# A change to a kernel

A Trainium2 kernel in Tile. Each change is traced through the code before it is run; then its result is given, and at the end why.

## The inputs

From the reference program:

~~~python
D_MODEL = 1024
BATCH = 1
SEQ = 2048
DEPTH = 1
DEC_BATCH = 8
DEC_SEQ = 16
PAST_LEN = 2048
CHUNK = 64
MIX_WIDTH = D_MODEL
M_WIDTH = MIX_WIDTH // 2
S_WIDTH = MIX_WIDTH - M_WIDTH
M_HEADS = 4
M_DK = M_WIDTH // M_HEADS
M_DV = M_DK
S_GROUPS = 4
CONV_W = 3
D_FF = 4 * D_MODEL
N_MOD = 6
EPS = 1e-6
OFF_Q = 0
OFF_K = OFF_Q + M_WIDTH
OFF_V = OFF_K + M_WIDTH
OFF_O = OFF_V + M_WIDTH
OFF_I = OFF_O + M_WIDTH
OFF_F = OFF_I + M_HEADS
OFF_B = OFF_F + M_HEADS
OFF_C = OFF_B + S_WIDTH
OFF_X = OFF_C + S_WIDTH
N_IN = OFF_X + S_WIDTH
kernel_name = "hybrid_mlstm_shortconv_streaming_step"
_drawn_inputs = setup_inputs
def setup_inputs(seed: int = 0) -> dict:
    key = jax.random.key(seed)
    ks = jax.random.split(key, 20)
    d = D_MODEL
    def nrm(k, shape, s):
        return s * jax.random.normal(k, shape, jnp.float32)
    b_in = nrm(ks[12], (DEPTH, N_IN), 0.02).at[:, OFF_F:OFF_B].add(jnp.linspace(3.0, 6.0, M_HEADS))
    return {
        "x_prompt": nrm(ks[0], (BATCH, SEQ, d), 1.0),
        "x_sample": nrm(ks[1], (DEC_BATCH, DEC_SEQ, d), 1.0),
        "c_prompt": nrm(ks[2], (BATCH, d), 1.0),
        "c_sample": nrm(ks[3], (DEC_BATCH, d), 1.0),
        "state_C": nrm(ks[4], (DEPTH, DEC_BATCH, M_HEADS, M_DK, M_DV), 0.1),
        "state_n": nrm(ks[5], (DEPTH, DEC_BATCH, M_HEADS, M_DK), 0.1),
        "state_m": nrm(ks[6], (DEPTH, DEC_BATCH, M_HEADS), 0.5),
        "state_conv": nrm(ks[7], (DEPTH, DEC_BATCH, CONV_W - 1, S_WIDTH), 1.0),
        "w_ada": nrm(ks[8], (DEPTH, d, N_MOD * d), 0.5 * d ** -0.5),
        "b_ada": nrm(ks[9], (DEPTH, N_MOD * d), 0.02),
        "g_norm1": 1.0 + nrm(ks[10], (DEPTH, d), 0.02),
        "w_in": nrm(ks[11], (DEPTH, d, N_IN), d ** -0.5),
        "b_in": b_in,
        "conv_w": nrm(ks[13], (DEPTH, CONV_W, S_WIDTH), CONV_W ** -0.5),
        "g_mix_out": 1.0 + nrm(ks[14], (DEPTH, MIX_WIDTH), 0.02),
        "w_out": nrm(ks[15], (DEPTH, MIX_WIDTH, d), MIX_WIDTH ** -0.5),
        "g_norm2": 1.0 + nrm(ks[16], (DEPTH, d), 0.02),
        "w_up": nrm(ks[17], (DEPTH, d, D_FF), d ** -0.5),
        "w_down": nrm(ks[18], (DEPTH, D_FF, d), D_FF ** -0.5),
        "g_final": 1.0 + nrm(ks[19], (d,), 0.02),
    }
def setup_inputs(seed=0):
    import zlib
    import numpy as np
    out = dict(_drawn_inputs(seed))
    spreads = {}
    factors = {'g_mix_out': 21.699, 'g_norm2': 6.222, 'g_final': 7.906}
    for name, (base, spread) in spreads.items():
        noise = np.random.default_rng([zlib.crc32(name.encode()), seed]).standard_normal(out[name].shape)
        drawn = base * np.exp(spread * noise) if base else spread * noise
        out[name] = __import__('jax').numpy.asarray(drawn.astype(out[name].dtype))
    for name, factor in factors.items():
        out[name] = (out[name] * factor).astype(out[name].dtype)
    return out
~~~

## The kernel

This version passes the check below. Parts that the changes do not touch are left out, as marked.

~~~python
from contextlib import ExitStack, nullcontext
import numpy as np
import concourse.bass as bass
import concourse.tile as tile
from concourse import mybir
from concourse._compat import with_exitstack
F32 = mybir.dt.float32
F32R = mybir.dt.float32r
AF = mybir.ActivationFunctionType
ALU = mybir.AluOpType
ADD, SUB, MUL, MAX, MIN = ALU.add, ALU.subtract, ALU.mult, ALU.max, ALU.min
D = 1024
KT = 8
H = 4
NB = 8
TS = 16
EPS = 1e-6
NTOK = 2048
BLOCKS = [(0, 384, False), (384, 256, True), (640, 384, False), (1024, 384, False),
          (1408, 384, False), (1792, 384, False)]
HALVES = [(0, 364), (364, 364), (728, 364), (1092, 364), (1456, 360), (1816, 360)]
HN = 364
# ... lines 23 to 27 left out
QUAD = ((0, 0), (0, 1), (1, 1), (1, 0))
# ... lines 29 to 37 left out
def tile_hybrid(ctx: ExitStack, tc: tile.TileContext, xT, cst, early, rows_in, vgb, wada,
                wq, wk, wo, wvg, wbcx, wout, wup, wdown, cn_in, conv_in,
# ... lines 40 to 44 left out
    dram = ctx.enter_context(tc.tile_pool(name="dram", bufs=1, space=DRAM))
    acc5 = const.tile([128, 384], F32, name="acc5")
    pA = ctx.enter_context(ExitStack())
    wraw = pA.enter_context(tc.tile_pool(name="wraw", bufs=4))
    wsp = pA.enter_context(tc.tile_pool(name="wsp", bufs=3))
    nrm = pA.enter_context(tc.tile_pool(name="nrm", bufs=1))
    psm = pA.enter_context(tc.tile_pool(name="psm", bufs=NAT, space=PSUM))
# ... lines 52 to 60 left out
    W = {}
    def wload(key, src, shape, eng):
        n = int(np.prod(shape))
        raw = wraw.tile([128, 1040], F32, name="wraw", tag="wraw")
        nc.sync.dma_start(raw[:, :n], src)
        hi = wsp.tile([128, 1040], F32R, name="whi", tag="whi")
        lo = wsp.tile([128, 1040], F32R, name="wlo", tag="wlo")
        act.activation(hi[:, :n], raw[:, :n], AF.Copy)
        ins = eng.tensor_tensor(lo[:, :n], raw[:, :n], hi[:, :n].bitcast(F32), SUB).ins
        W[key] = tuple(z[:, :n].rearrange("p (a b) -> p a b", a=shape[0]) for z in (hi, lo))
        return ins
    sched = []
    def load(key, src, shape, eng=dve):
        sched.append(("load", (key, src, shape, eng)))
    def run(fn, *args):
        sched.append(("run", (fn, args)))
    def emit(ahead):
        loads = [e[1] for e in sched if e[0] == "load"]
        done = 0
        def fetch(upto):
            nonlocal done
            while done < min(upto, len(loads)):
                key, src, shape, eng = loads[done]
                if shape is None:
                    ada_load(*src)
                elif done < 3:
                    wload(key, src, shape, eng)
                else:
                    with tc.high_priority():
                        wload(key, src, shape, eng)
# ... lines 91 to 100 left out
    def mm3(out, lh, rh, first, last):
        pe.matmul(out, lh[0], rh[0], start=first, stop=False)
        pe.matmul(out, lh[0], rh[1], start=False, stop=False)
        pe.matmul(out, lh[1], rh[0], start=False, stop=last)
    def newton(out, v, y0, t, z=None, first=True):
        if first:
            dve.tensor_tensor(t, y0, y0, MUL)
        dve.scalar_tensor_tensor(t, t, -0.5, v, MUL, MUL)
        dve.scalar_tensor_tensor(out, t, 1.5, y0 if z is None else z, ADD, MUL)
    epst = const.tile([128, 1], F32, name="epst")
    dve.memset(epst, EPS)
    def rstd_parts(ps, n, scale):
        v = nrm.tile([128, 384], F32, name="rv", tag="rv")[:, :n]
        y0 = nrm.tile([128, 384], F32, name="ry", tag="ry")[:, :n]
        t = nrm.tile([128, 384], F32, name="rt", tag="rt")[:, :n]
        act.activation(y0, ps, AF.Ln, scale=scale, bias=epst)
        dve.tensor_scalar(v, ps, scale, EPS, MUL, ADD)
        act.activation(y0, y0, AF.Exp, scale=-0.5)
        act.activation(t, y0, AF.Square)
        return v, y0, t
    def sq_split(sq, n):
        hi = nrm.tile([128, 384], F32R, name="sqhi", tag="rt")[:, :n]
        lo = nrm.tile([128, 384], F32R, name="sqlo", tag="rv")[:, :n]
        act.activation(hi, sq, AF.Copy)
        dve.tensor_tensor(lo, sq, hi.bitcast(F32), SUB)
        return hi, lo
    def colsum(hl, n):
        ps = psm.tile([128, 512], F32, name="rms", tag="at")[:, :n]
        pe.matmul(ps, onesr, hl[0], start=True, stop=False)
        pe.matmul(ps, onesr, hl[1], start=False, stop=True)
        return ps
    def sq_add(acc, xk, first, n, eng=pool):
        if first:
            act.activation(acc, xk, AF.Square)
        else:
            sq = nrm.tile([128, 384], F32, name="sq", tag="sq", bufs=2)[:, :n]
            act.activation(sq, xk, AF.Square)
            eng.tensor_tensor(acc, acc, sq, ADD)
    def sumsq(xt, n, eng=pool, keep=False):
        acc = acc5[:, :n] if keep else nrm.tile([128, 384], F32, name="sacc", tag="sacc")[:, :n]
        for k in range(KT):
            sq_add(acc, xt[:, k, :n], k == 0, n, eng)
        return acc
    def rms_from(acc, n, out, split=False):
# ... lines 145 to 149 left out
        v, y0, t = rstd_parts(ps, n, 1.0 / D)
        newton(out, v, y0, t, first=False)
    def rtile(n):
        return nrm.tile([128, 384], F32, name="rbca", tag="rbca")[:, :n]
    def modulate(xt, r, c0, c1, npr, vA, vB, hi, lo, on_act=False):
        n = c1 - c0
        np_ = min(c1, npr) - c0
        for k in range(KT):
# ... lines 158 to 161 left out
            elif np_ > 0:
# ... lines 163 to 167 left out
            act.activation(hi[:, k, c0:c1], t, AF.Copy)
            dve.tensor_tensor(lo[:, k, c0:c1], t, hi[:, k, c0:c1].bitcast(F32), SUB)
# ... lines 170 to 179 left out
    pa = pA.enter_context(tc.tile_pool(name="pa", bufs=1))
    ctx.enter_context(tc.manual_schedule(engines={mybir.EngineType.PE}))
    x1s = [dram.tile([128, KT * n], F32, name=f"x1s{i}") for i, (_, n, _) in enumerate(BLOCKS)]
    x1r = [dram.tile([128, n], F32, name=f"x1r{i}") for i, (_, n, _) in enumerate(BLOCKS)]
    def seg(t0, n):
        return slice(KT * t0, KT * (t0 + n))
    def load_x(i):
        t0, n, _ = BLOCKS[i]
# ... lines 188 to 210 left out
    def ada_load(grp, s, raw=None):
        if raw is None:
            raw = pa.tile([128, 1032], F32, name="araw", tag=("araw", "cs0", "cs1")[s % 3])[:, :1024]
        nc.sync.dma_start(raw, wada[grp * 16 + s])
        W["ada", grp, s] = raw
    def ada_step(grp, s):
# ... lines 217 to 219 left out
        raw = W["ada", grp, s]
        for j in range(4):
            pe.matmul(adaps[half][32 * j:32 * j + 32], scs[:, k, :], raw[:, j * 256:j * 256 + 256],
                      start=(k == 0), stop=(k == KT - 1), tile_position=(0, 32 * j))
    def ada_end(grp, half):
# ... lines 225 to 233 left out
        for v2 in range(2):
            v = grp * 2 + v2
            src = pt[:, :, 64 * v2:64 * v2 + 64].rearrange("p b (j x) -> p j b x", j=2)[:, :, :, 0:9]
            dve.tensor_tensor(modT[:, v, ks].rearrange("p (j b) r -> p j b r", j=2), src,
# ... lines 238 to 263 left out
    def mod1(i, cuts):
        t0, n, smp = BLOCKS[i]
        npr = n - 128 if smp else n
        hi = pa.tile([128, KT, 384], F32R, name="hhi", tag="hhi")
        lo = pa.tile([128, KT, 384], F32R, name="hlo", tag="hlo")
        hcur[i] = (hi, lo)
        for c0, c1 in zip(cuts, cuts[1:]):
            modulate(xs[i], hcur["r", i], c0, c1, npr, 1, 0, hi, lo, i == 2)
    def mmtile(n):
        return psm.tile([128, 512], F32, name="mm", tag="mm", bufs=NMM)[:, :n]
    def proj(h, key, n, ps=None, k0=0, k1=KT, order=tuple(range(KT))):
        w = W[key]
# ... lines 276 to 281 left out
    def plan_block(i):
# ... lines 283 to 299 left out
        def begin_s():
            if smp:
                Z["cs"] = {}
                css = [pa.tile([128, 1032], F32, name="cs", tag=nm) for nm in ("araw", "cs0", "cs1")]
                css.append(xfull[i][:, 2048:3080])
                for hh in range(H):
                    cs = css[hh].rearrange("p (b e) -> p b e", b=NB)
                    with tc.issue_after(state["mark"]):
# ... lines 308 to 313 left out
        def vg(half, t, kks=(0, 1), tag="mm"):
# ... lines 315 to 318 left out
            sl = slice(t * 128, t * 128 + 128)
            for kk in kks:
                w = W["vg", i, half, kk]
                for k in range(4 * kk, 4 * kk + 4):
                    mm3(ps[:, :260], (h[0][:, k, sl], h[1][:, k, sl]), (w[0][:, k % 4], w[1][:, k % 4]),
# ... lines 324 to 331 left out
        def gates1():
# ... lines 333 to 339 left out
            dve.scalar_tensor_tensor(Z["lf"], fg, 0.0, e1, MIN, SUB)
        def gates2():
# ... lines 342 to 357 left out
            if smp:
                for b in range(NB):
                    sl = slice(npr + TS * b, npr + TS * b + TS)
                    dve.tensor_tensor_scan(M[:, sl], LF[:, sl], LI[:, sl], sm[:, b:b + 1], ADD, MAX)
# ... lines 362 to 366 left out
            dve.tensor_tensor(A, LI, Bc, SUB)
            dve.tensor_tensor(NM, Bc, M[:, :n], SUB)
            for c in range(npr // 128):
                sl = slice(c * 128, c * 128 + 128)
                mp = mprev if c == 0 else M[:, c * 128 - 1:c * 128]
                dve.tensor_scalar(NG[:, sl], NM[:, sl], mp, None, ADD)
# ... lines 373 to 386 left out
        def gates3():
            pt = psm.tile([128, 3, 3, 4], F32, name="pt", tag="at")
            for t in range(nt):
                sl = slice(t * 128, t * 128 + 128)
                pe.transpose(pt[:, t, 0, :], Z["A"][:, sl], ident[:4, :4])
                pe.transpose(pt[:, t, 1, :], Z["M"][:, sl], ident[:4, :4])
# ... lines 393 to 403 left out
        def qproj(hh):
            ps = proj(Z["h"], ("q", i, hh), n)
            Z["am"] = act.activation(Z["qT"][:, hh, :n], ps, AF.Identity, bias=bch[:, 0, hh:hh + 1]).ins
# ... lines 407 to 413 left out
        def hd_pre(c):
            if c:
                with tc.issue_after(Z["mark"]):
                    return hd_pre_(c)
            hd_pre_(c)
        def hd_pre_(c):
            sl = slice(c * 128, c * 128 + 128)
            smpc = c * 128 >= npr
            bc = pa.tile([128, 2, H, 128], F32, name="bc", tag="bc", bufs=2)
            for w in range(2):
                src = Z["scr"][:, w, sl]
                nc.gpsimd.dma_start(bc[:, w], src.unsqueeze(0).to_broadcast([128, 4, 128]))
# ... lines 426 to 428 left out
            Z["hd", c] = dict(X=X, gb=bc[:, 1], sl=sl, smpc=smpc)
            if c:
                hd_exp(c)
        def hd_exp(c):
            X, gb = Z["hd", c]["X"], Z["hd", c]["gb"]
            with tc.issue_after(Z["am"]):
# ... lines 435 to 437 left out
        def hd_s(c):
            Y = Z["hd", c]
            sl, kT, qT = Y["sl"], Z["kT"], Z["qT"]
            Y["qg"] = pa.tile([128, H, 128], F32, name="qg", tag="qg")
            Z["mark"] = state["mark"] = pool.tensor_tensor(Y["qg"], qT[:, :, sl], Y["gb"], MUL).ins
            pkt = psm.tile([128, H, 128], F32, name="pkt", tag="at")
            for hh in range(H):
                pe.transpose(pkt[:, hh], kT[:, hh, sl], ident)
            pS = psm.tile([128, H, 128], F32, name="pS", tag="at")
            for hh in range(H):
                pe.matmul(pS[:, hh], kT[:, hh, sl], qT[:, hh, sl], start=True, stop=True)
# ... lines 449 to 454 left out
            if Y["smpc"]:
                Y["km"] = []
                for e in range(2):
                    km = (kT, qT)[e][:, :, 256:384]
                    pool.tensor_tensor(km, kw, bmask[:, e:e + 1].unsqueeze(2).to_broadcast([128, H, 128]), MUL)
                    Y["km"].append(km)
# ... lines 461 to 470 left out
        def hd_num_(c, heads):
            Y = Z["hd", c]
            smpc, qg, sW = Y["smpc"], Y["qg"], Y["sW"]
            for hh in heads:
                pr, j = hh // 2, hh % 2
                if j == 0:
                    Y["pn"].append(psm.tile([128, 2, 129], F32, name="pn", tag="at"))
# ... lines 478 to 484 left out
                if smpc:
                    for e in range(2):
                        for p in range(4):
                            sl = slice(32 * p, 32 * p + 32)
                            pe.matmul(pn[sl, j], qz[:, e, sl], Z["cs"][hh][:, 2 * p + e],
# ... lines 490 to 494 left out
                hp = slice(2 * pr, 2 * pr + 2)
                den, ssq, hn = Y["den"], Y["ssq"], Y["hn"]
                dve.tensor_tensor(den[:, hp], pn[:, :, 128], Z["cols"][:, c, 1, hp], MAX)
                dve.scalar_tensor_tensor(den[:, hp], pn[:, :, 128], -1.0, den[:, hp], MUL, MAX)
                act.activation(hn[:, hp], pn[:, :, 0:128], AF.Copy)
                for h2 in (2 * pr, 2 * pr + 1):
                    act.activation(sW[:, h2], hn[:, h2], AF.Square, accum_out=ssq[:, h2:h2 + 1])
        def hd_norm_(c):
            Y = Z["hd", c]
# ... lines 504 to 517 left out
        def hd_upd(c, heads, q=0):
            Y = Z["hd", c]
            kw, gb = Y["kw"], Y["gb"]
            if Y["smpc"]:
                hh, cs = heads[0], Z["cs"][heads[0]]
                for b0 in (4 * q, 4 * q + 2):
                    pu = psm.tile([128, 2, 129], F32, name="pu", tag="at")
                    sl = slice(16 * b0, 16 * b0 + 32)
                    for j in range(2):
                        pe.matmul(pu[:, j], Y["km"][j][sl, hh], Z["vext"][sl, c, hh], start=True, stop=True,
# ... lines 528 to 546 left out
        def hd_out(c):
            Y = Z["hd", c]
            sl = Y["sl"]
# ... lines 550 to 553 left out
            dve.tensor_tensor(val, ph, Z["sig"][:, :, sl], MUL)
            act.activation(Z["mhi"][:, 0:4, sl], val, AF.Copy)
            pool.tensor_tensor(Z["mlo"][:, 0:4, sl], val, Z["mhi"][:, 0:4, sl].bitcast(F32), SUB)
        def cx(g):
            ps = proj(Z["h"], ("x", i, g), n)
            Z["xv"] = pa.tile([128, 384], F32, name="xv", tag="xv")[:, :n]
            Z["am"] = act.activation(Z["xv"], ps, AF.Identity, bias=bch[:, 5, g:g + 1]).ins
        def cc(g):
# ... lines 562 to 571 left out
            if smp:
                us = pa.tile([128, NB, TS + 2], F32, name="us", tag="us")
                dve.tensor_copy(us[:, :, 0:2], Z["cvs"][:, g])
                dve.scalar_tensor_tensor(us[:, :, 2:TS + 2], ps[:, npr:n].rearrange("p (b s) -> p b s", b=NB),
                                         bch[:, 4, g:g + 1],
                                         xv[:, npr:n].rearrange("p (b s) -> p b s", b=NB), ADD, MUL)
                nc.sync.dma_start(sconv_o[:, g], us[:, :, TS:TS + 2])
                ys = yc[:, npr:n].rearrange("p (b s) -> p b s", b=NB)
                dve.tensor_scalar(ys, us[:, :, 0:TS], convw[:, g, 0:1], None, MUL)
                for j in (1, 2):
                    dve.scalar_tensor_tensor(ys, us[:, :, j:j + TS], convw[:, g, j:j + 1], ys, MUL, ADD)
# ... lines 583 to 585 left out
        def cb_(g):
# ... lines 587 to 589 left out
            sq = nrm.tile([128, 384], F32, name="csq", tag="sq", bufs=2)[:, :n]
            act.activation(sq, yb, AF.Square)
            Z["yb"], Z["csq"] = yb, sq_split(sq, n)
# ... lines 593 to 598 left out
        def cend_(g):
            yb = Z["yb"]
            p2 = colsum(Z["csq"], n)
            v, y0, t = rstd_parts(p2, n, 1.0 / 128)
            dve.scalar_tensor_tensor(yb, yb, gmix[:, 4 + g:5 + g], y0, MUL, MUL)
            newton(yb, v, y0, t, yb, first=False)
            ia = act.activation(Z["mhi"][:, 4 + g, :n], yb, AF.Copy)
            iv = (dve if g == 3 else pool).tensor_tensor(Z["mlo"][:, 4 + g, :n], yb, Z["mhi"][:, 4 + g, :n].bitcast(F32), SUB)
            Z["last"] = (ia.ins, iv.ins)
        def mod1_after():
            with tc.issue_after(Z["last"][0]), tc.issue_after(Z["last"][1]):
                mod1(i + 1, [0, BLOCKS[i + 1][1]])
        def stats1_after():
            with tc.issue_after(Z["am"]):
# ... lines 613 to 624 left out
        def at(pos, fn, *a):
            sides.setdefault(pos, []).append((fn, a))
# ... lines 627 to 652 left out
        late = []
# ... lines 654 to 663 left out
        else:
# ... lines 665 to 674 left out
            for hh in range(4):
                for q in range(2):
                    if hh < 2:
                        at(s0 + 10 + 2 * hh + q, hd_upd, 1, [hh], q)
                    else:
                        late.append((hd_upd, 1, [hh], q))
# ... lines 681 to 690 left out
        if i == 0:
            run(warm)
            order = [0, 8, 1, 9, 2, 10, 11, 3, 12, 13, 14, 15, None, 4, 5]
            for s in order:
                if s is None:
                    run(first_mod, 1)
                elif s < 8:
                    run(vg, s % 2, s // 2, (0,), "at" if s % 2 else "mm")
                else:
                    run(ada_step, 0, s)
            load(("vg", 0, 1, 1), wvg[3], (4, 260))
            for half in range(2):
                for t in range(nt):
                    unit(vg, half, t, (1,))
        else:
            for half in range(2):
                for kk in range(2):
                    load(("vg", i, half, kk), wvg[half * 2 + kk], (4, 260))
                for t in range(nt):
                    unit(vg, half, t)
        for ch in "k0 q0 k1 q1 o0 k2 q2 k3 q3 o1 o2 o3".split():
            wt, fn = dict(k=(wk, kproj), q=(wq, qproj), o=(wo, oproj))[ch[0]]
            load((ch[0], i, int(ch[1])), wt[int(ch[1])], (KT, 128))
            unit(fn, int(ch[1]))
        for g in range(4):
            for nm, off, fn in (("x", 2, cx), ("c", 1, cc), ("b", 0, cb)):
                load((nm, i, g), wbcx[3 * g + off], (KT, 128), pool if nm == "c" else dve)
                unit(fn, g)
        load(("w", i, 0), wout[0], (KT, 128))
        run(outp, 0, 0, 7)
        run(cend, 3)
        load(("w", i, 1), wout[1], (KT, 128))
        run(outp, 1, 0, 7)
        load(("w", i, 2), wout[2], (KT, 128))
        run(outp, 2, 0, 2)
        run(outp, 0, 7, 8)
        run(outp, 1, 7, 8)
        run(outp, 2, 2, 8)
        if not last:
            run(mod1_after)
        for c in range(3, KT):
            load(("w", i, c), wout[c], (KT, 128), pool if c % 3 == 2 else dve)
            run(outp, c, 0, 8)
            if late:
                run(*late.pop(0))
        run(fin)
    def stats2_end(i):
        t0, n, _ = BLOCKS[i]
        r = rtile(n)
        rms_from(hcur["acc2", i], n, r)
        nc.sync.dma_start(x1r[i], r)
# ... lines 742 to 754 stand in the diff
        act.activation(y0, ps, AF.Ln, scale=1.0 / D, bias=epst)
        dve.tensor_scalar(v, ps, 1.0 / D, EPS, MUL, ADD)
        act.activation(y0, y0, AF.Exp, scale=-0.5)
        act.activation(t, y0, AF.Square)
        newton(r, v, y0, t, first=False)
    B = {}
    NP = len(HALVES) // 2
    us = [[dram.tile([128, 4, 7 * HALVES[2 * p][1]], F32, name=f"us{p}_{g}") for g in range(4)] for p in range(NP)]
    wsu = [dram.tile([128, 4, 512], F32, name=f"wsu{j}") for j in range(16)]
    wsd = [dram.tile([128, 4, 2048], F32, name=f"wsd{g}") for g in range(4)]
    def pieces(t0, n):
        for i, (b0, bn, _) in enumerate(BLOCKS):
            lo, hi = max(t0, b0), min(t0 + n, b0 + bn)
            if lo < hi:
                yield i, lo - b0, hi - lo, lo - t0
    def segments(t0, n):
        cuts = sorted({t0, t0 + n, *(c for c in (SPLIT, SPLIT + NB * TS) if t0 < c < t0 + n)})
        return [(a - t0, b - t0, SPLIT <= a < SPLIT + NB * TS) for a, b in zip(cuts, cuts[1:])]
    def split_w(key, src, n, bufs):
        hi = B["wl"].tile([128, n], F32R, name="whi", tag="whi", bufs=bufs)
        lo = B["wl"].tile([128, n], F32R, name="wlo", tag="wlo", bufs=bufs)
        act.activation(hi, src, AF.Copy)
        dve.tensor_tensor(lo, src, hi.bitcast(F32), SUB)
        W[key] = tuple(z.rearrange("p (a b) -> p a b", b=128) for z in (hi, lo))
    ORDER = (1, 6, 5, 7, 2, 3, 4)
    PLACE = {1: 0, 2: 1, 4: 2}
    SUMS = {5: 0, 6: 1, 7: 2, 3: 3}
    def wtile():
        return B["wr"].tile([128, 512], F32, name="wraw", tag="wraw", bufs=10)
    def fetch_w(p, j):
        raw = W["raw", p, j] = {}
        names = (("a", 0), ("a", 3), ("a", 2), ("a", 1)) if p == 0 else [("s", i) for i in ORDER]
        for kind, i in names:
            raw[kind, i] = wtile()
            if kind == "a":
                src = wup[j][:, i * 512:i * 512 + 512]
            elif i in PLACE:
                src = wup[j][:, PLACE[i] * 512:PLACE[i] * 512 + 512]
            else:
                src = wsu[j][:, SUMS[i]]
            nc.sync.dma_start(raw[kind, i], src)
    def prep_w(p, j, q):
        raw = W["raw", p, j]
        i = ORDER[q]
        if p == 0:
# ... lines 800 to 806 stand in the diff
            elif i == 7:
                comb(7, raw["a", 0], raw["a", 3], SUB)
            elif i == 3:
                comb(3, raw["a", 1], raw["s", 6], SUB)
            elif i in PLACE:
                raw["s", i] = raw["a", PLACE[i]]
        split_w((p, j, i), raw["s", i], 512, 8)
    def sums_down(z):
        g, cq = z // 4, z % 4
        if "sd" not in B:
            B["sd"] = B["stg"].tile([128, 5, 4, HN], F32, name="stg", tag="stg").rearrange("p a b c -> p (a b c)")
            B["sdn"] = 0
        base = 2048 * (B["sdn"] % 2)
        B["sdn"] += 1
        r = B["sd"][:, base:base + 2048].rearrange("p (a b) -> p a b", a=4)
        t = B["sd"][:, 4096:6144].rearrange("p (a b) -> p a b", a=4)
        sl = slice(512 * cq, 512 * cq + 512)
        nc.sync.dma_start(r, wdown[4 * g:4 * g + 4, :, sl].rearrange("a p b -> p a b"))
        dve.tensor_tensor(t[:, 0], r[:, 3], r[:, 2], ADD)
# ... lines 826 to 832 stand in the diff
            pe.matmul(out, lh, rh, start=first and z == 0, stop=z == len(seq) - 1, skip_group_check=not first)
    def open_up():
        pA.close()
        up = B["up"] = ctx.enter_context(ExitStack())
        def p(name, **kw):
# ... lines 838 to 844 stand in the diff
        soon = p("bh16", bufs=1)
        B["h"] = {i: soon if i in (1, 6) else late for i in ORDER}
        B["ps"] = p("bps", bufs=1, space=PSUM)
# ... lines 848 to 853 stand in the diff
        for c in range(2):
            t0, _ = HALVES[2 * p + c]
# ... lines 856 to 863 stand in the diff
        x = B["st"][:, c + 2 * kh, :, :n]
        eng = pool if (c, kh) == (0, 1) else dve
        eng.tensor_tensor(x, x, B["r"][:, c, :n].unsqueeze(1).to_broadcast([128, 4, n]), MUL)
        for a, b, smp in segments(t0, n):
            if smp:
                for v, op in ((4, MUL), (3, ADD)):
                    z4 = x[:, :, a:b].rearrange("p k (b s) -> p k b s", b=NB)
                    m4 = modT[:, v, 4 * kh:4 * kh + 4, 1:9].unsqueeze(3).to_broadcast([128, 4, NB, TS])
                    dve.tensor_tensor(z4, z4, m4, op)
            else:
                for k in range(4):
                    kk = 4 * kh + k
                    act.activation(x[:, k, a:b], x[:, k, a:b], AF.Identity, scale=modT[:, 4, kk, 0:1],
                                   bias=modT[:, 3, kk, 0:1])
    def stage_sum(p, z):
        n = HALVES[2 * p][1]
        b11, b12, b21, b22, t2 = (B["st"][:, j, :, :n] for j in range(5))
        o, x, y = ((b12, b12, b11), (t2, b22, b12), (b11, t2, b11), (b21, b21, t2))[z]
        dve.tensor_tensor(o, x, y, SUB)
    def stage_split(p, q):
        n = HALVES[2 * p][1]
# ... lines 885 to 893 stand in the diff
        ct = B["ct"].tile([128, 7, n], F32, name="ct", tag="ct")
        banks = [B["ps"].tile([128, 512], F32, name=f"bk{z}", tag=f"bk{z}", bufs=2)[:, :n] for z in range(4)]
        c11, c12, c21, c22 = (ct[:, z] for z in (0, 1, 2, 3))
        for q, i in enumerate(ORDER):
            w, h = W[p, j, i], B["hc", i]
            bk = banks[{1: 0, 2: 0, 6: 1, 3: 1, 5: 2, 7: 3, 4: 3}[i]]
            mm12(bk, [(w[0][:, k], w[1][:, k]) for k in range(4)], [(h[0][:, k], h[1][:, k]) for k in range(4)],
                 i not in (2, 4))
            if i == 1:
                act.activation(c21, bk, AF.Copy)
            elif i == 2:
                act.activation(c11, bk, AF.Relu)
            else:
                o, x = {6: (c21, c21), 5: (c12, c21), 7: (c22, c12), 3: (c12, c12), 4: (c21, c21)}[i]
# ... lines 908 to 920 stand in the diff
        B["up"].close()
        def p(name, **kw):
            return ctx.enter_context(tc.tile_pool(name=name, reuse_waits="tile", **kw))
        B["acc"] = p("dacc", bufs=1)
        B["y"] = p("dy", bufs=1)
        B["nb"] = p("dnb", bufs=1)
        B["uc"] = p("duc", bufs=1)
# ... lines 928 to 966 stand in the diff
            a = B["a", p, i, cd]
            dve.tensor_tensor(a, a, ps, ADD)
    def y_load(p):
        n = HALVES[2 * p][1]
        y = B["y"].tile([128, 2, KT, n], F32, name="y", tag="y")
        B["yt"] = y
        for c in range(2):
            t0, _ = HALVES[2 * p + c]
            for i, off, ln, at in pieces(t0, n):
                src = x1s[i].rearrange("p (k t) -> p k t", k=KT)
                nc.sync.dma_start(y[:, c, :, at:at + ln], src[:, :, off:off + ln])
    def combine(p, cd, i):
        a = {i: B["a", p, i, cd] for i in ORDER if ("a", p, i, cd) in B}
        if i == 6:
            dve.tensor_tensor(a[6], a[6], a[1], ADD)
        elif i == 7:
            dve.tensor_tensor(a[7], a[7], a[6], ADD)
            dve.tensor_tensor(a[6], a[6], a[5], ADD)
            dve.tensor_tensor(a[5], a[5], a[7], ADD)
            close(p, cd, 1, 1, a[5])
        elif i == 2:
            dve.tensor_tensor(a[1], a[1], a[2], ADD)
            close(p, cd, 0, 0, a[1])
        elif i == 3:
            dve.tensor_tensor(a[3], a[3], a[6], ADD)
            close(p, cd, 1, 0, a[3])
    def gate(p, cd, ch, mh, z):
        t0, n = HALVES[2 * p + ch]
        for c2 in range(2):
            k = 4 * mh + 2 * cd + c2
            y = B["yt"][:, ch, k]
            for b0, b1, smp in segments(t0, n):
                d, yy = z[:, c2, b0:b1], y[:, b0:b1]
                if smp:
                    t = B["nb"].tile([128, 128], F32, name="gs", tag="gs")
                    t3 = t.rearrange("p (b s) -> p b s", b=NB)
                    dve.tensor_tensor(t3, d.rearrange("p (b s) -> p b s", b=NB),
                                      modT[:, 5, k, 1:9].unsqueeze(2).to_broadcast([128, NB, TS]), MUL)
# ... lines 1005 to 1011 stand in the diff
            y = B["yt"][:, ch, 4 * mh + 2 * cd + c2]
            if (p, ch) not in B["ssk"]:
                B["ssk"].add((p, ch))
# ... lines 1015 to 1031 stand in the diff
        rstd_into(ps, v, y0, t, r)
        y = B["yt"]
        for q in range(4):
            for k in (2 * q, 2 * q + 1):
                dve.scalar_tensor_tensor(y[:, ch, k], y[:, ch, k], gf[:, k:k + 1], r, MUL, MUL)
            nc.sync.dma_start(yT[:, KT * t0 + 2 * q * n:KT * t0 + (2 * q + 2) * n],
                              y[:, ch, 2 * q:2 * q + 2].rearrange("p k t -> p (k t)"))
    def phase_b():
        late = open_up()
        hl = ("2hi", "2lo", "7hi", "3hi", "3lo", "4hi", "4lo", "7lo", "5lo", "5hi")
        for z in hl:
            late.tile([128, 4, HN], F32R, name=f"h{z}", tag=f"h{z}")
        ups = [(p, j) for p in range(NP) for j in range(16)]
        stage_load(0)
        fetch_w(0, 0)
        parts = ((0, 0), (1, 0), (1, 1), (0, 1))
        for c, kh in parts:
            stage_mod(0, c, kh)
        for z in (0, 1):
            stage_sum(0, z)
        for q in range(7):
            if q == 3:
                stage_sum(0, 2)
            if q == 6:
                stage_sum(0, 3)
# ... lines 1057 to 1081 stand in the diff
                if nxt:
                    prep_w(*nxt, q)
                if q == 1 and before:
                    before()
                for fn, args in plan.get(p, {}).get((j, q), ()):
                    fn(*args)
                if z == 0 and q == 2:
                    stats_last()
            up_unit(p, j, between)
        B["sums"]()
# ... lines 1092 to 1123 stand in the diff
                           (pa, "qT", 1536, 1), (pa, "sig", 1536, 1), (pl, "mlo", 3072, 3)):
        z = pl_.tile([128, w], F32, name=nm, tag=nm, bufs=2 if nm == "x" else 1)
        spots += [z[:, j * 1024:j * 1024 + 1024] for j in range(c_)]
    spots.append(pa.tile([128, 2, H, 128], F32, name="bc", tag="bc", bufs=2).rearrange("p a b c -> p (a b c)"))
    for s in range(8):
        ada_load(0, s, spots[s])
    w0lo = None
    for half in range(2):
        ins = wload(("vg", 0, half, 0), wvg[half * 2], (4, 260), dve if half else pool)
        w0lo = w0lo or ins
    for s in range(8, 16):
        if s == 13:
            wload(("vg", 0, 0, 1), wvg[1], (4, 260), pool)
        ada_load(0, s, spots[s])
    nc.sync.dma_start(vgbc, vgb.to_broadcast([128, 520]))
    stats1(0)
    for s in range(8):
        if s == 4:
            stats1_end(0)
            xh = pl.tile([128, KT, 384], F32, name="mhi", tag="mhi")
            for k in range(4):
                mark = dve.tensor_tensor(xh[:, k], xs[0][:, k], hcur["r", 0], MUL).ins
            with tc.issue_after(mark):
                dve.tensor_scalar(nbo, bch[:, 2, :], -1.0, None, MUL)
        ada_step(0, s)
    def first_mod(half):
        with tc.high_priority():
            first_mod_(half)
    def first_mod_(half):
        ada_end(0, half)
        if half == 0:
            hcur[0] = tuple(pa.tile([128, KT, 384], F32R, name=nm, tag=nm) for nm in ("hhi", "hlo"))
        hi, lo = hcur[0]
        ks = slice(4 * half, 4 * half + 4)
        for c0 in (0, 128, 256):
            cs_ = slice(c0, c0 + 128)
            for k in range(4 * half, 4 * half + 4):
                dve.tensor_scalar(xh[:, k, cs_], xh[:, k, cs_], modT[:, 1, k, 0:1], modT[:, 0, k, 0:1], MUL, ADD)
            act.activation(hi[:, ks, cs_], xh[:, ks, cs_], AF.Copy)
            dve.tensor_tensor(lo[:, ks, cs_], xh[:, ks, cs_], hi[:, ks, cs_].bitcast(F32), SUB)
        if half == 0:
            with tc.issue_after(w0lo):
                for k in range(4, KT):
                    pool.tensor_tensor(xh[:, k], xs[0][:, k], hcur["r", 0], MUL)
    def warm():
        z = psm.tile([128, 512], F32, name="warm", tag="at")
        for _ in range(10):
            pe.matmul(z[:, :128], ones, ones, start=True, stop=True)
    run(first_mod, 0)
    for i in range(len(BLOCKS)):
        plan_block(i)
# ... lines 1175 to 1178 left out
def _layout(inp):
    f = {k: np.asarray(v) for k, v in inp.items()}
# ... lines 1181 to 1183 left out
    xT = np.concatenate([x[t0:t0 + n].reshape(n, KT, 128).transpose(2, 1, 0).reshape(128, KT * n)
                         for t0, n, _ in BLOCKS], 1)
# ... lines 1186 to 1197 left out
    for hf in range(2):
# ... lines 1199 to 1201 left out
        halves.append(m.reshape(2, 4, 128, 260).transpose(0, 2, 1, 3).reshape(2, 128, 1040))
# ... lines 1203 to 1207 left out
    wup = np.stack([u6[kh, :, :, mh].transpose(2, 1, 0, 3) for mh, kh in QUAD], 2).reshape(16, 128, 2048)
    d7 = f["w_down"][0].reshape(2, 4, 4, 128, 2, 4, 128)
    wdown = np.stack([d7[kh, :, :, :, mh].transpose(0, 2, 3, 1, 4) for mh, kh in QUAD], 1).reshape(16, 128, 2048)
# ... lines 1211 to 1225 left out
    arrs = dict(xT=xT, cst=cst, early=early, rows_in=rows, vgb=vgb, wada=wada, wq=wq, wk=wk, wo=wo, wvg=wvg,
                wbcx=bcx, wout=wout, wup=wup, wdown=wdown, cn_in=cn, conv_in=conv)
    return {k: np.ascontiguousarray(v) for k, v in arrs.items()}
# ... lines 1229 to 1241 left out
def kernel(**inputs):
# ... lines 1243 to 1248 left out
    args = [nc.dram_tensor(k, a.shape, _mybir.dt.from_np(a.dtype), kind="ExternalInput").ap()
            for k, a in arrays.items()]
# ... lines 1251 to 1255 left out
~~~

## The check

Each version is built for the chip and then run in the instruction-level simulator with its race detector on. The run must end, and the outputs must be finite and agree with the reference within bounds. A version can fail by a data race, a semaphore race, a deadlock, NaN or inf, wrong values, a read of memory that it has not written, or a refusal by the build. The simulator fills memory that was never written with NaN and refuses most reads of bytes that still belong to an earlier tile. Tile gives a tile its slot at its first write; tiles of one tag take their slots in the order in which the code first writes them, while other ready work may be reordered; a deadlock over slots is found when the kernel is built.

## Change 1, to the kernel above

~~~diff
--- before.py
+++ after.py
@@ -742,13 +742,10 @@
     def stats_last():
         i = len(BLOCKS) - 1
         n = BLOCKS[i][1]
-        nb, ps_ = B["nb"], B["ps"]
+        ps_ = B["ps"]
         ps = ps_.tile([128, 512], F32, name="st", tag="bk0", bufs=2)[:, :n]
         pe.matmul(ps, ones, acc5[:, :n], start=True, stop=True)
-        v = nb.tile([128, 384], F32, name="bv", tag="bv")[:, :n]
-        y0 = nb.tile([128, 384], F32, name="by", tag="by")[:, :n]
-        t = nb.tile([128, 384], F32, name="bt", tag="bt")[:, :n]
-        r = nb.tile([128, 384], F32, name="br", tag="br")[:, :n]
+        v, y0, t, r = (wtile()[:, :n] for _ in range(4))
         rstd_into(ps, v, y0, t, r)
         nc.sync.dma_start(x1r[i], r)
     def rstd_into(ps, v, y0, t, r):
@@ -800,7 +797,7 @@
             def comb(i, x, y, op):
                 t = raw["s", i] = wtile()
                 dve.tensor_tensor(t, x, y, op)
-                nc.sync.dma_start(wsu[j][:, SUMS[i]], t)
+                nc.gpsimd.dma_start(wsu[j][:, SUMS[i]], t)
             if i == 6:
                 comb(5, raw["a", 3], raw["a", 2], ADD)
                 comb(6, raw["s", 5], raw["a", 0], SUB)
@@ -826,7 +823,7 @@
         dve.tensor_tensor(t[:, 2], r[:, 0], r[:, 3], SUB)
         dve.tensor_tensor(t[:, 1], t[:, 0], r[:, 0], SUB)
         dve.tensor_tensor(t[:, 3], r[:, 1], t[:, 1], SUB)
-        nc.sync.dma_start(wsd[g][:, :, sl], t)
+        nc.gpsimd.dma_start(wsd[g][:, :, sl], t)
     def mm12(out, w, x, first):
         seq = [(w[k][a], x[k][b]) for k in range(len(w)) for a, b in ((0, 0), (0, 1), (1, 0))]
         for z, (lh, rh) in enumerate(seq):
@@ -838,7 +835,6 @@
             return up.enter_context(tc.tile_pool(name=name, reuse_waits="tile", **kw))
         B["wr"] = p("bwr", bufs=1)
         B["ct"] = p("bct", bufs=2)
-        B["nb"] = p("bnb", bufs=1)
         late, soon = p("bh", bufs=1), None
         B["stg"] = p("bstg", bufs=1)
         B["wl"] = p("bwl", bufs=1)
@@ -848,6 +844,7 @@
         return late
     def stage_load(p):
         n = HALVES[2 * p][1]
+        eng = nc.sync if p else nc.gpsimd
         st = B["stg"].tile([128, 5, 4, HN], F32, name="stg", tag="stg")
         r = B["stg"].tile([128, 2, HN], F32, name="rst", tag="rst")
         B["st"] = st
@@ -856,8 +853,8 @@
             for i, off, ln, at in pieces(t0, n):
                 src = x1s[i].rearrange("p (k t) -> p k t", k=KT)
                 for kh in range(2):
-                    nc.sync.dma_start(st[:, c + 2 * kh, :, at:at + ln], src[:, 4 * kh:4 * kh + 4, off:off + ln])
-                nc.sync.dma_start(r[:, c, at:at + ln], x1r[i][:, off:off + ln])
+                    eng.dma_start(st[:, c + 2 * kh, :, at:at + ln], src[:, 4 * kh:4 * kh + 4, off:off + ln])
+                eng.dma_start(r[:, c, at:at + ln], x1r[i][:, off:off + ln])
         B["r"] = r
     def stage_mod(p, c, kh):
         t0, n = HALVES[2 * p + c]
@@ -885,9 +882,10 @@
         i = ORDER[q]
         src = B["st"][:, {1: 0, 6: 4, 5: 1, 7: 0, 2: 2, 4: 2, 3: 3}[i], :, :n]
         hp = B["h"][i]
-        hi, lo = (hp.tile([128, 4, HN], F32R, name=f"h{i}{z}", tag=f"h{i}{z}")[:, :, :n] for z in ("hi", "lo"))
+        hi, lo = (hp.tile([128, 4, HN], F32R, name=f"h{i}{z}", tag=f"h{i}{z}", bufs=1 + (i == 1))[:, :, :n]
+                  for z in ("hi", "lo"))
         act.activation(hi, src, AF.Copy)
-        (pool if q > 4 else dve).tensor_tensor(lo, src, hi.bitcast(F32), SUB)
+        dve.tensor_tensor(lo, src, hi.bitcast(F32), SUB)
         B["hc", i] = (hi, lo)
     def up_unit(p, j, between):
         n = HALVES[2 * p][1]
@@ -908,13 +906,13 @@
                 dve.tensor_tensor(o, x, bk, ADD)
             between(q)
         act.activation(ct[:, 1:4], ct[:, 1:4], AF.Relu)
-        act.activation(ct[:, 0:4], ct[:, 0:4], AF.Square)
+        B["mark"] = act.activation(ct[:, 0:4], ct[:, 0:4], AF.Square).ins
         def sums():
             dve.tensor_tensor(c12, c12, c11, SUB)
             dve.tensor_tensor(ct[:, 4], c22, c12, SUB)
             dve.tensor_tensor(ct[:, 5], ct[:, 4], c11, SUB)
             dve.tensor_tensor(ct[:, 6], c21, ct[:, 4], SUB)
-            nc.sync.dma_start(us[p][j // 4][:, j % 4], ct.rearrange("p a b -> p (a b)"))
+            nc.gpsimd.dma_start(us[p][j // 4][:, j % 4], ct.rearrange("p a b -> p (a b)"))
         B["sums"] = sums
     SLOT = {1: 0, 2: 2, 3: 3, 5: 1, 6: 4, 7: 5, 4: 6}
     def open_down():
@@ -928,39 +926,45 @@
         B["wr"] = p("dwr", bufs=1)
         B["wl"] = p("dwl", bufs=1)
         B["ps"] = p("dps", bufs=1, space=PSUM)
-    def d_fetch(p, g, q):
+    def d_fetch(p, g, q, e):
         n = HALVES[2 * p][1]
-        i = ORDER[q]
+        i, gg = ORDER[q], 2 * g + e
         raw = B["uc"].tile([128, 4, HN], F32, name="ur", tag="ur", bufs=2)[:, :, :n]
-        nc.sync.dma_start(raw, us[p][g][:, :, SLOT[i] * n:SLOT[i] * n + n])
+        nc.sync.dma_start(raw, us[p][gg][:, :, SLOT[i] * n:SLOT[i] * n + n])
         w = B["wr"].tile([128, 2048], F32, name="wraw", tag="wraw", bufs=2)
-        nc.sync.dma_start(w, wdown[4 * g + PLACE[i]] if i in PLACE else wsd[g][:, SUMS[i]])
-        W["dr", p, g, q] = raw, w
-    def d_prep(p, g, q):
+        nc.sync.dma_start(w, wdown[4 * gg + PLACE[i]] if i in PLACE else wsd[gg][:, SUMS[i]])
+        W["dr", p, g, q, e] = raw, w
+    def d_prep(p, g, q, e):
         n = HALVES[2 * p][1]
-        raw, w = W["dr", p, g, q]
-        split_w((p, g, q, 0), w[:, 0:1024], 1024, 4)
+        raw, w = W["dr", p, g, q, e]
+        split_w((p, g, q, e, 0), w[:, 0:1024], 1024, 4)
         hi = B["uc"].tile([128, 4, HN], F32R, name="uhi", tag="uhi", bufs=2)[:, :, :n]
         lo = B["uc"].tile([128, 4, HN], F32R, name="ulo", tag="ulo", bufs=2)[:, :, :n]
         act.activation(hi, raw, AF.Copy)
         dve.tensor_tensor(lo, raw, hi.bitcast(F32), SUB)
-        split_w((p, g, q, 1), w[:, 1024:2048], 1024, 4)
-        B["uh", p, g, q] = (hi, lo)
-    def d_mul(p, g, q, cd, mid=None):
+        split_w((p, g, q, e, 1), w[:, 1024:2048], 1024, 4)
+        B["uh", p, g, q, e] = (hi, lo)
+    def d_bank(n):
+        return B["ps"].tile([128, 2, 512], F32, name="dn", tag="dn", bufs=4)[:, :, :n]
+    def d_mul(p, g, q, e, cd, mid=None):
         n = HALVES[2 * p][1]
         i = ORDER[q]
-        w, x = W[p, g, q, cd], B["uh", p, g, q]
-        ps = B["ps"].tile([128, 2, 512], F32, name="dn", tag="dn", bufs=3)[:, :, :n]
+        w, x = W[p, g, q, e, cd], B["uh", p, g, q, e]
+        if e == 0:
+            B["dn", cd] = d_bank(n)
+        ps = B["dn", cd]
         for c2 in range(2):
-            mm12(ps[:, c2], [(w[0][:, 4 * c2 + k], w[1][:, 4 * c2 + k]) for k in range(4)],
-                 [(x[0][:, k], x[1][:, k]) for k in range(4)], True)
+            seq = [(w[a][:, 4 * c2 + k], x[b][:, k]) for k in range(4) for a, b in ((0, 0), (0, 1), (1, 0))]
+            for z, (lh, rh) in enumerate(seq):
+                pe.matmul(ps[:, c2], lh, rh, start=z == 0 and e == 0, stop=z == len(seq) - 1 and e == 1)
             if mid and c2 == 0:
                 mid()
-        if g == 3 and i == 4:
+        if e == 0:
+            return
+        if g == 1 and i == 4:
             with tc.high_priority():
-                close(p, cd, 0, 1, ps, True)
-            return
-        if g == 0:
+                close(p, cd, 0, 1, ps)
+        elif g == 0:
             B["a", p, i, cd] = B["acc"].tile([128, 2, HN], F32, name=f"a{i}{cd}", tag=f"a{i}{cd}")[:, :, :n]
             act.activation(B["a", p, i, cd], ps, AF.Copy)
         else:
@@ -1005,7 +1009,7 @@
                     dve.tensor_tensor(yy, yy, t, ADD)
                 else:
                     dve.scalar_tensor_tensor(yy, d, modT[:, 5, k, 0:1], yy, MUL, ADD)
-    def close(p, cd, ch, mh, z, late=False):
+    def close(p, cd, ch, mh, z):
         n = HALVES[2 * p + ch][1]
         gate(p, cd, ch, mh, z)
         for c2 in range(2):
@@ -1015,17 +1019,17 @@
                 B["ss", ch] = B["nb"].tile([128, HN], F32, name=f"ss{ch}", tag=f"ss{ch}")[:, :n]
                 act.activation(B["ss", ch], y, AF.Square)
                 continue
-            sq = B["nb"].tile([128, HN], F32, name="bsq", tag="bsq", bufs=2)[:, :n]
+            sq = B["nb"].tile([128, HN], F32, name="bsq", tag="bsq", bufs=4)[:, :n]
             act.activation(sq, y, AF.Square)
-            if late and cd and p == NP - 1:
-                B["more"].append(sq)
+            if (ch, mh, cd) in ((0, 1, 1), (1, 0, 1)) and p == NP - 1:
+                B["more", ch].append(sq)
             else:
                 pool.tensor_tensor(B["ss", ch], B["ss", ch], sq, ADD)
     def final(p, ch):
         t0, n = HALVES[2 * p + ch]
         nb = B["nb"]
-        ps = B["ps"].tile([128, 512], F32, name="st", tag="st", bufs=2)[:, :n]
-        parts = [B["ss", ch], *(B["more"] if p == NP - 1 and ch == 0 else [])]
+        ps = d_bank(n)[:, 0]
+        parts = [B["ss", ch], *(B["more", ch] if p == NP - 1 else [])]
         for z, sq in enumerate(parts):
             pe.matmul(ps, ones, sq, start=z == 0, stop=z == len(parts) - 1)
         v, y0, t, r = (nb.tile([128, HN], F32, name=f"f{z}", tag=f"f{z}", bufs=2)[:, :n] for z in "vytr")
@@ -1057,25 +1061,28 @@
             stage_split(0, q)
             prep_w(0, 0, q)
         plan = {0: {}, 1: {}}
-        for p, z in ((0, plan[0]), (1, plan[1])):
-            mods = ((10, 3), (11, 3), (12, 3), (13, 3)) if p == 0 else ((13, 1), (13, 4), (14, 1), (14, 3))
+        for p, z in plan.items():
+            mods = ((9, 3), (10, 3), (11, 3), (12, 3)) if p == 0 else ((12, 3), (12, 6), (13, 2), (13, 5))
             for at_, (c, kh) in zip(mods, parts):
                 z[at_] = [(stage_mod, (p + 1, c, kh))]
-            for at_, k in zip(((14, 0), (14, 2)) if p == 0 else ((14, 5), (14, 6)), (0, 1)):
-                z.setdefault(at_, []).append((stage_sum, (p + 1, k)))
-            for q in range(7):
-                z[15, q] = [(stage_sum, (p + 1, {3: 2, 6: 3}[q]))] if q in (3, 6) else []
-                z[15, q].append((stage_split, (p + 1, q)))
+            z[14, 0] = [(stage_sum, (p + 1, 0))]
+            z[14, 1] = [(stage_sum, (p + 1, 1))]
+            z[14, 3] = [(stage_split, (p + 1, 0))]
+            z[14, 5] = [(stage_sum, (p + 1, 2))]
+            for q in range(1, 7):
+                z[15, q] = [(stage_split, (p + 1, q))]
+            z[15, 5].append((stage_sum, (p + 1, 3)))
         sums = 0
         B["sums"] = None
         for z, (p, j) in enumerate(ups):
             nxt = ups[z + 1] if z + 1 < len(ups) else None
             if nxt:
                 fetch_w(*nxt)
-            if p + 1 < NP and j == (8, 11)[p]:
+            if p + 1 < NP and j == (7, 11)[p]:
                 B.pop("sd", None)
-                stage_load(p + 1)
-            if (p == 1 and j < 11 and j % 2 == 0) or (p == 2 and j < 15 and sums < 16):
+                with tc.issue_after(B["mark"]):
+                    stage_load(p + 1)
+            if (p == 1 and j < 11 and j % 2 == 0) or (p == 2 and j % 8 in (0, 1, 3, 4, 6)):
                 sums_down(sums)
                 sums += 1
             def between(q, p=p, j=j, nxt=nxt, before=B["sums"]):
@@ -1092,32 +1099,33 @@
         assert sums == 16
         open_down()
         B["ssk"] = set()
-        B["more"] = []
-        ds = [(p, g, q) for p in range(NP) for g in range(4) for q in range(7)]
+        B["more", 0], B["more", 1] = [], []
+        ds = [(p, g, q, e) for p in range(NP) for g in range(2) for q in range(7) for e in range(2)]
         d_fetch(*ds[0])
         d_fetch(*ds[1])
         d_prep(*ds[0])
-        for z, (p, g, q) in enumerate(ds):
+        for z, (p, g, q, e) in enumerate(ds):
+            i = ORDER[q]
             end = z + 1 == len(ds)
             if z + 2 < len(ds):
                 d_fetch(*ds[z + 2])
-            if g == 3 and q == 0:
+            if (g, q, e) == (1, 0, 0):
                 y_load(p)
-            if g == 3 and ORDER[q] == 4:
+            if g and i == 4 and e == 0:
                 for cd in range(2):
                     a = B["a", p, 4, cd]
                     dve.tensor_tensor(a, a, B["a", p, 7, cd], ADD)
                     gate(p, cd, 0, 1, a)
-            d_mul(p, g, q, 0)
+            d_mul(p, g, q, e, 0)
             if not end:
                 d_prep(*ds[z + 1])
-            if g == 3:
-                combine(p, 0, ORDER[q])
-            d_mul(p, g, q, 1, (lambda: final(p, 1)) if end else None)
-            if g == 3:
-                combine(p, 1, ORDER[q])
-            if p and g == 0 and q in (0, 1):
-                final(p - 1, q)
+            if g and e:
+                combine(p, 0, i)
+            d_mul(p, g, q, e, 1, (lambda: final(p, 1)) if end else None)
+            if g and e:
+                combine(p, 1, i)
+            if p and (g, q) == (0, 1):
+                final(p - 1, e)
         final(NP - 1, 0)
     spots = []
     for pl_, nm, w, c_ in ((pa, "hhi", 3072, 3), (pa, "hlo", 3072, 3), (pl, "x", XW, 3), (pa, "kT", 1536, 1),
~~~

### Trace

**Step 1. The hunks in order.**
- `stats_last` drops pool `bnb`; its four scratch tiles come from `wtile()` (tag `wraw`, 10 slots of 512 fp32).
- `comb`, `sums_down` and `sums` send their DRAM writes (`wsu`, `wsd`, `us`) from `nc.gpsimd`. `open_up` loses `bnb`. `stage_load` takes `nc.gpsimd` for p = 0.
- `stage_split` gives tags `h1hi` and `h1lo` two slots, and `lo` always goes to `dve`.
- `up_unit` records `B["mark"]`, which orders `stage_load(p + 1)`.
- `d_fetch`, `d_prep`, `d_mul` gain an index `e`; two groups accumulate in one `dn` tile, with four buffers instead of three.
- `close` loses `late`; `B["more", ch]` is per half; `bsq` has four slots; `final` takes its bank from `d_bank`.
- `plan` moves `stage_mod`, `stage_sum`, `stage_split`; in particular `z[14, 3] = [(stage_split, (p + 1, 0))]`.
- The down loop runs over (p, g in 0..1, q, e), and `sums_down` gets a new timetable.

**Step 2. Do the four `wtile()` tiles of `stats_last` block the `wraw` slots?** It runs at z = 0, q = 2, after `fetch_w(0, 1)` (four tiles) and `prep_w(0, 1, 0..2)`, which makes s5 and s6. Six tiles are live, and v, y0, t, r make ten. The next first write is s7 at q = 3. It reads a0 and a3, so their slots cannot serve it, but v has its last reader in the first line of `newton`, y0 and t in the second, and r in the DMA to `x1r[i]`. None of those waits on s7. With slots drawn from a free pool, one comes back. A width of 384 fits in 512.

**Step 3. Are the moved DRAM writes still ordered with their readers?** `wsu`, `wsd` and `us` are tiles of pool `dram`, so Tile records each write and puts a semaphore before the later `nc.sync` read. The Trainium skill's page on DMA says that two DMAs are ordered only by the completion semaphore, so the change of queue does not matter while that wait exists. No dtype changes, and every operand is DRAM or SBUF, so issue from GpSimd is legal.

**Step 4. Space in the up phase.** Removed: 4 × 1536 = 6144 bytes. Added: 2 × 4 × 364 × 4 = 11648 bytes. Net growth is 5504 bytes per partition. The printed up pools are `wraw` 20480, `ct` 20416, late h 58240, staging 32032, `wl` 32768, and h1/h6 with the doubling 34944, which gives 198880. The const pool stands in left-out lines, so the total cannot be formed.

**Step 5. The moved split.** `stage_split(p + 1, 0)` has `i = ORDER[0] = 1`. It writes a new `h1hi`/`h1lo` pair and ends with `B["hc", i] = (hi, lo)`. The second slot keeps the old bytes intact. But which pair does the next unit look up? `up_unit` reads, for each q, `w, h = W[p, j, i], B["hc", i]`, at trace time and with no key for p.

By hand, p = 0: `ups` is (0,0) … (0,15), (1,0) …. Unit (0,14), q = 0 reads `B["hc", 1]`, the pair of p = 0. After its q = 3, `between(3)` finds `plan[0][14, 3]` and runs `stage_split(1, 0)`, so `B["hc", 1]` is now the pair of p = 1. Unit (0,15), q = 0 then multiplies `W[0, 15, 1]` by the pair of p = 1.

Before the change, the split stood at (15, 0), after the q = 0 product of the last unit, so the rebinding came after the last reader. No printed line restores the old pair. The double buffer protects the bytes of p = 0 but not the name under which they are found.

For p = 0 both widths are 364, so the product is finite and wrong: the first product of unit 15 comes from tokens 728 to 1455 instead of 0 to 727. It enters `c21` and `c11`, and everything built from them.

**Step 6. The same trip for p = 1.** `HALVES[2][1]` is 364 and `HALVES[4][1]` is 360. At (1, 14), q = 3, `stage_split(2, 0)` has `n = HALVES[4][1] = 360` and cuts its tiles with `[:, :, :n]`, so `B["hc", 1]` holds views of shape [128, 4, 360]. Unit (1, 15), q = 0 has its own n = 364 and `banks = [...][:, :n]`, so `bk` is [128, 364]. `mm12` calls `pe.matmul(out, lh, rh, ...)` with an output of 364 columns and a moving operand of 360. A matmul writes one output column per moving column, so the operands do not fit. This is met while the instructions are being traced, before any run. That the builder compares the two counts is not in the printed lines, and the Trainium skill does not say. A matmul instruction with unequal counts has no meaning, so a refusal there is the natural result; without one, the values of step 5 are wrong anyway.

**Step 7. The other plan entries.** `stage_sum` z = 0 and z = 1 run at (14, 0) and (14, 1), after the last `stage_mod`, at (12, 3) or (13, 5). Split q = 0 reads staging slot 0 (b11) before z = 2 overwrites it at (14, 5). Split q = 4 reads slot 2 before z = 3 rewrites it at (15, 5), and q = 6 reads it afterwards. The splits at (15, q), q from 1 to 6, follow the product of that q, so those names rebind in time.

**Step 8. `sums_down` count and staging.** For p = 1, j = 0, 2, 4, 6, 8, 10 gives six. For p = 2, j % 8 in (0, 1, 3, 4, 6) gives ten. `assert sums == 16` holds. `B.pop("sd", None)` comes at j = 11, after the sixth use. `B["mark"]` exists by j = 7.

**Step 9. The down phase.** A `dn` tile is 2 × 512 fp32 = 4096 bytes, two banks, and four of them fill all eight. Each c2 group has its own bank. `start` is true only at z = 0 with e = 0, and e = 1 adds into the same tile through `B["dn", cd]`, as the rule on `first_mm` asks. `final` takes one more of the four slots while at most two are open. The index `gg = 2 * g + e` covers 0 to 3. `B["more", 0]` and `B["more", 1]` each get two squares, and `bsq` has four slots.

**Step 10. Weighing.** Only step 5 and its continuation in step 6 stay open. The rebinding is certain on every schedule, because it happens in Python order. For p = 0 it would give wrong values at run time; for p = 1 it hands a 360-column operand to a 364-column output, which the build meets before any run. The forecast is therefore a refusal by the build, with wrong values as the second possibility if the builder does not compare the counts.

Verdict before the run: the build refuses it (chance of passing: 4 in 100).

### Result

The version was refused by the build.

~~~text
AssertionError: matmul output free dimension mismatch: expected 360 (rhs free dimension), but got 364
  line 1184, in tile_hybrid: phase_b()
  line 1097, in phase_b: up_unit(p, j, between)
  line 898, in up_unit: mm12(bk, [(w[0][:, k], w[1][:, k]) for k in range(4)], [(h[0][:, k], h[1][:, k]) for k in range(4)],
  line 830, in mm12: pe.matmul(out, lh, rh, start=first and z == 0, stop=z == len(seq) - 1, skip_group_check=not first)
~~~

## Trying a fix

Steps 5 and 6 found this fault: the message's 360 (rhs) is the p = 2 pair under `B["hc", 1]`, its 364 the output `bk` of unit (1, 15). Both lookup and store need p in the key; no other printed name rebinds before its last reader.

~~~diff
--- before.py
+++ after.py
@@ -887,5 +887,5 @@
         act.activation(hi, src, AF.Copy)
         dve.tensor_tensor(lo, src, hi.bitcast(F32), SUB)
-        B["hc", i] = (hi, lo)
+        B["hc", p, i] = (hi, lo)
     def up_unit(p, j, between):
         n = HALVES[2 * p][1]
@@ -894,5 +894,5 @@
         c11, c12, c21, c22 = (ct[:, z] for z in (0, 1, 2, 3))
         for q, i in enumerate(ORDER):
-            w, h = W[p, j, i], B["hc", i]
+            w, h = W[p, j, i], B["hc", p, i]
             bk = banks[{1: 0, 2: 0, 6: 1, 3: 1, 5: 2, 7: 3, 4: 3}[i]]
             mm12(bk, [(w[0][:, k], w[1][:, k]) for k in range(4)], [(h[0][:, k], h[1][:, k]) for k in range(4)],
~~~

With p in the key, unit (p, 15) finds its own pair, whose bytes the second slot of `h1hi` and `h1lo` keeps while the early split fills the other. The patch adds no tile. What the refusal hid remains open: the up-phase space total of step 4, the `wraw` slots of step 2, and the new down loop with its four `dn` tiles. The counts printed above favour a pass. Chance of passing: 82 in 100.

The patched version passed the check.

The run confirms the key: the build accepts the patched version and its values agree with the reference, though it was not run on a chip. The patch cures the fault, since each unit now looks up its own pair, and it keeps the early split and the second slot of `h1hi` and `h1lo`. It adds no order. The new down loop passed with the other hunks; no run tested it alone.

## Why change 1 failed

The deciding rule comes from the message: a matmul's output must have as many free columns as its rhs (FP8 DoubleRow apart). Where the two widths agree, as in unit (0, 15), this check lets the wrong operand through.

On a chip. The build refuses this version, so no program exists and nothing reaches a chip.

The trace in hindsight. The forecast was right, by the real cause, found in steps 5 and 6.

One statement in step 5 is false: "comes from tokens 728 to 1455 instead of 0 to 727". For i = 1, `src` is staging slot 0, which is c = 0, kh = 0 and no sum yet. So it is tokens 728 to 1091 instead of 0 to 363.

Step 1 also says that `B["mark"]` orders `stage_load(p + 1)`. `tc.issue_after` adds edges only from instructions on the engine of the marked instruction, here an `act.activation`, while the DMAs of `stage_load(p + 1)` are issued from `nc.sync`, so it puts no edge on them. The forecast does not rest on it.

Step 6 guessed that the builder compares the two counts; the message settles that it does. The wrong values at p = 0 were not run, and the patched version does not have them, since its key holds p. Step 10 says that only steps 5 and 6 stay open, yet step 4 had left its space total open because of left-out lines; the patched version was built with the same buffers, so they fit.

To carry over. When a split or load for the next pass is moved ahead of a lookup that the current pass still makes, check the dictionary key of that lookup as well as the slot count. Test passes of unequal width, and those of equal width, where a shape check sees nothing.
